# A change to a kernel

A Trainium2 kernel in Tile for eight cores. Each change is traced through the code before it is run; then its result is given, and at the end why.

## The inputs

From the reference program:

~~~python
D_MODEL = 1024
BATCH = 1
SEQ = 2048
DEPTH = 1
CHUNK = 64
CONV_A_GROUPS = 8
CONV_A_GROUP_DIM = D_MODEL // 16
CONV_A_DIM = CONV_A_GROUPS * CONV_A_GROUP_DIM
CONV_A_WIDTH = 3
DN_HEADS = 4
DN_HEAD_DIM = D_MODEL // 8
DN_DIM = DN_HEADS * DN_HEAD_DIM
DN_CONV_WIDTH = 4
MIX_DIM = CONV_A_DIM + DN_DIM
IN_PROJ_DIM = 3 * CONV_A_DIM + 4 * DN_DIM + 2 * DN_HEADS
N_GROUPS = 4
EXPERTS_PER_GROUP = 8
N_EXPERTS = N_GROUPS * EXPERTS_PER_GROUP
TOP_K = 2
EXPERT_FF = D_MODEL // 2
MOE_BLOCK = 128
EPS = 1e-6
kernel_name = "hybrid_conv_deltanet_hmoe_block"
_drawn_inputs = setup_float32
def setup_float32(seed: int = 0) -> dict:
    key = jax.random.key(0)
    ks = jax.random.split(key, 18)
    f32 = jnp.float32
    def normal(k, shape, scale):
        return jax.random.normal(k, shape, f32) * scale
    def gain(k, shape):
        return 1.0 + 0.05 * jax.random.normal(k, shape, f32)
    dt = jnp.exp(jax.random.uniform(ks[7], (DEPTH, DN_HEADS), f32, math.log(1e-3), math.log(1e-1)))
    return {
        "x": normal(ks[0], (BATCH, SEQ, D_MODEL), 1.0),
        "mix_norm_g": gain(ks[1], (DEPTH, D_MODEL)),
        "w_in": normal(ks[2], (DEPTH, D_MODEL, IN_PROJ_DIM), D_MODEL ** -0.5),
        "conv_a_w": normal(ks[3], (DEPTH, CONV_A_WIDTH, CONV_A_DIM), CONV_A_WIDTH ** -0.5),
        "conv_a_norm_g": gain(ks[4], (DEPTH, CONV_A_DIM)),
        "dn_conv_w": normal(ks[5], (DEPTH, DN_CONV_WIDTH, 3 * DN_DIM), DN_CONV_WIDTH ** -0.5),
        "dn_a_log": jnp.log(jax.random.uniform(ks[6], (DEPTH, DN_HEADS), f32, 1.0, 16.0)),
        "dn_dt_bias": dt + jnp.log(-jnp.expm1(-dt)),
        "dn_norm_g": gain(ks[8], (DEPTH, DN_HEAD_DIM)),
        "w_out": normal(ks[9], (DEPTH, MIX_DIM, D_MODEL), MIX_DIM ** -0.5),
        "ffn_norm_g": gain(ks[10], (DEPTH, D_MODEL)),
        "router_group_w": normal(ks[11], (DEPTH, D_MODEL, N_GROUPS), D_MODEL ** -0.5),
        "router_expert_w": normal(ks[12], (DEPTH, D_MODEL, N_EXPERTS), D_MODEL ** -0.5),
        "w_gate": normal(ks[13], (DEPTH, N_EXPERTS, D_MODEL, EXPERT_FF), D_MODEL ** -0.5),
        "w_up": normal(ks[14], (DEPTH, N_EXPERTS, D_MODEL, EXPERT_FF), D_MODEL ** -0.5),
        "w_down": normal(ks[15], (DEPTH, N_EXPERTS, EXPERT_FF, D_MODEL), EXPERT_FF ** -0.5),
        "final_norm_g": gain(ks[16], (D_MODEL,)),
    }
def setup_float32(seed=0):
    import zlib
    import numpy as np
    out = dict(_drawn_inputs(seed))
    spreads = {}
    factors = {}
    for name, (base, spread) in spreads.items():
        noise = np.random.default_rng([zlib.crc32(name.encode()), seed]).standard_normal(out[name].shape)
        drawn = base * np.exp(spread * noise) if base else spread * noise
        out[name] = __import__('jax').numpy.asarray(drawn.astype(out[name].dtype))
    for name, factor in factors.items():
        out[name] = (out[name] * factor).astype(out[name].dtype)
    return out
def setup_inputs():
    return {k: jnp.asarray(v).astype(jnp.bfloat16) for k, v in setup_float32(0).items()}
~~~

## The kernel

This version passes the check below. Parts that the changes do not touch are left out, as marked.

~~~python
import ml_dtypes
import numpy as np
import concourse.bass as bass
from concourse import mybir
from concourse.libnrt import ArmIdentity
from concourse.replica_groups import get_dma_mask_from_physical
from concourse.kernels.custom_comms.mesh import tile_mesh_allgather_device, tile_mesh_einops_device
F32 = mybir.dt.float32
BF = mybir.dt.bfloat16
I32 = mybir.dt.int32
U32 = mybir.dt.uint32
AF = mybir.ActivationFunctionType
OP = mybir.AluOpType
AX = mybir.AxisListType
GROUPS = [list(range(8))]
BIG = 1.0e30
EPS = 1e-6
def input_shard_spec():
    e = ("core_a", "core_b", "hbm")
    return {
        "w_gate": (None, e, None, None),
        "w_up": (None, e, None, None),
        "w_down": (None, e, None, None),
    }
ARMS = 128
PLACE = {ArmIdentity(k, n=ARMS).logical: ArmIdentity(k, n=ARMS).pa for k in range(ARMS)}
def _route(src, dst):
    return get_dma_mask_from_physical(PLACE[src].phys % ARMS, PLACE[dst].phys % ARMS)
# ... lines 29 to 52 left out
def kernel(tc, ins, outs):
    nc = tc.nc
    out = outs[0]
    V, S, T, G = nc.vector, nc.scalar, nc.tensor, nc.gpsimd
# ... lines 57 to 69 left out
    hall = [nc.dram_tensor(f"hall{w}", [1024, 1024], BF) for w in range(2)]
    part = [nc.dram_tensor(f"part{w}", [1024 + 128, 1024], BF) for w in range(2)]
    pid = nc.sync.partition_id()
    vpid = nc.vector.partition_id()
    def row128(ap):
        return ap.rearrange("(n p) -> n p", p=128)
# ... lines 76 to 78 left out
    ):
        def ps(shape, dt=F32):
            return psp.tile(shape, dt, name="bank", tag="bank")
        onesb = keep.tile([128, 128], BF, name="onesb")
        V.memset(onesb[:], 1.0)
        identt = keep.tile([128, 131], BF, name="identt")
        G.dma_start(out=identt[:], in_=d_identb[:, :])
        identb = identt[:, 0:128]
        vecA = keep.tile([56, 128], BF, name="vecA")
# ... lines 88 to 90 left out
        xs = keep.tile([128, 2, 1024], BF, name="xs")
# ... lines 92 to 94 left out
        xh = keep.tile([3, 1024], BF, name="xh")
        nc.sync.dma_start(out=xh[:], in_=x[bass.ds((pid * 256 + 2045) % 2048, 3), :])
        core = keep.tile([128, 2], F32, name="core")
        nc.sync.dma_start(out=core[:], in_=d_core[bass.ds(pid, 1), :].to_broadcast([128, 2]))
        vecB = keep.tile([17, 128], BF, name="vecB")
# ... lines 100 to 102 left out
        eps_t = keep.tile([128, 4], F32, name="eps_t")
# ... lines 104 to 106 left out
        ones32 = keep.tile([128, 128], F32, name="ones32")
        V.memset(ones32[:], 1.0)
        sel = keep.tile([128, sel_np.shape[1]], F32, name="sel")
        ident = sel[:, 0:128]
        ucum = sel[:, 128:256]
        selb = keep.tile([128, selb_np.shape[1]], BF, name="selb")
# ... lines 113 to 117 left out
        small = keep.tile([128, small_np.shape[1]], F32, name="small")
        w_out = keep.tile([128, 8, 1024], BF, name="w_out", tag="wout")
        wr_b = keep.tile([128, 8, 36], BF, name="wr_b")
        gf8 = keep.tile([8, 128], BF, name="gf8")
        gfb = keep.tile([128, 1024], BF, name="gfb")
        gfin = keep.tile([128, 1024], BF, name="gfin")
        wmoe = {}
        def silu2(out, e, src):
            S.activation(e, src, AF.Tanh, scale=0.5)
            V.scalar_tensor_tensor(out, e, 1.0, src, OP.add, OP.mult)
        def behind(i, after, reason):
            if after is not None:
                tc.add_manual_dep(i.ins, after.ins.name, mybir.DependencyInfo(mybir.DependencyClass.Sync, mybir.DependencyReason.DATA), reason=reason)
        def load_moe(names, into=None, eng=nc.sync, after=None, **kw):
            for j, nm in enumerate(names):
                kind, m = nm[:2], int(nm[2])
                src = {"wg": "w_gate", "wu": "w_up", "wd": "w_down"}[kind]
                kt = 4 if kind == "wd" else 8
                if into is None:
                    wmoe[nm] = keep.tile([128, kt, 4096 // kt], BF, name=nm, **kw)[:]
                else:
                    wmoe[nm] = into[:, j * 4096:j * 4096 + 4096].rearrange("p (k f) -> p k f", k=kt)
                i = eng.dma_start(out=wmoe[nm], in_=ins[src][0, m].rearrange("(k p) f -> p k f", p=128))
                behind(i, after, "rows of the first wave go first")
        with tc.sbuf_pool(name="p1", bufs=1) as p1, tc.sbuf_pool(name="wk", bufs=2) as wk, tc.manual_schedule(engines={nc.scalar.engine, nc.tensor.engine, nc.sync.engine}):
            xq = p1.tile([96, 32], BF, name="xq")
            nc.sync.dma_start(out=xq[:], in_=x[bass.ds((pid * 256 + 2045) % 2048, 3), :].rearrange("r (p f) -> (r p) f", f=32))
            wba = p1.tile([128, 8, 8], BF, name="wba")
            nc.sync.dma_start(out=wba[:], in_=w_in[:, 3584:3592].rearrange("(k p) n -> p k n", p=128))
            adt = p1.tile([128, 2, 4], BF, name="adt")
# ... lines 148 to 151 left out
            zt = p1.tile([128, 1024], BF, name="zt")
            G.memset(zt[:], 0.0)
            wt = {}
            def load_w(g):
                wt[g] = keep.tile([128, 8, 512], BF, name="win", tag="win", bufs=3)
                nc.sync.dma_start(out=wt[g][:], in_=w_in[:, g * 512:(g + 1) * 512].rearrange("(k p) n -> p k n", p=128))
# ... lines 158 to 162 left out
            st = p1.tile([128, 4], F32, name="st")
            V.memset(st[:], 1.0)
            warm2 = ps([128, 512])
            junk = wk.tile([128, 1024], BF, name="junk", tag="rs")
            vT_ps = ps([128, 56], BF)
            T.transpose(vT_ps[:], vecA[:], identb[0:56, 0:56])
            vT = keep.tile([128, 56], F32, name="vT")
# ... lines 170 to 172 left out
            diagq = keep.tile([128, 4, 4, 128], BF, name="diagq", tag="x2")
            diagk = keep.tile([128, 4, 8, 128], BF, name="diagk", tag="t16")
            def diag(j, n):
                return diagq[:, j, n, :] if n < 4 else diagk[:, j, n - 4, :]
            def mk_diag(n, eng):
                for j in range(4):
                    eng.tensor_scalar(diag(j, n), identb, vT[:, 8 + j * 12 + n:9 + j * 12 + n], None, OP.mult)
            for n in (4, 5, 6, 7, 0, 1):
                mk_diag(n, G)
            hn = keep.tile([128, 2, 1024], BF, name="hn", tag="t8", bufs=1)
            hT = p1.tile([128, 8, 260], BF, name="hT")
            rh = p1.tile([128, 4], F32, name="rh")
            hmask = p1.tile([96, 3], F32, name="hmask")
# ... lines 186 to 190 left out
            jh = wk.tile([128, 1024], BF, name="jh", tag="oo")
            V.scalar_tensor_tensor(jh[:], xs[:, 1, :], 1.0, xs[:, 1, :], OP.mult, OP.mult, accum_out=st[:, 1:2])
            jq = p1.tile([96, 32], F32, name="jq")
# ... lines 194 to 213 left out
            hx = p1.tile([128, 8, 4], F32, name="hx")
            V.tensor_tensor(hx[:, :, 0:3], tph[:, :, 0:3], vT[:, 0:8].unsqueeze(2).to_broadcast([128, 8, 3]), OP.mult)
            V.scalar_tensor_tensor(hT[:, :, 0:3], hx[:, :, 0:3], core[:, 0:1], rh[:, 0:3].unsqueeze(1).to_broadcast([128, 8, 3]), OP.mult, OP.mult)
            def proj(g, m):
                pp = ps([128, 260])
                for k in range(8):
                    T.matmul(pp[:, 0:259], lhsT=wt[g][:, k, m * 128:(m + 1) * 128], rhs=hT[:, k, 0:259], start=(k == 0), stop=(k == 7))
                return pp
            qkv = p1.tile([128, 12, 256], BF, name="qkv")
            pjs = {}
            sqs = {}
            def conv_p(n):
                pjs[n] = proj(3 + n // 4, n % 4)
            def conv_cp(n):
                pp = pjs[n]
                pjs[n] = wk.tile([128, 260], BF, name="pj", bufs=4)
                S.copy(pjs[n][:, 0:259], pp[:, 0:259])
            def conv_a(n):
                conv_p(n)
                conv_cp(n)
            def conv_b(n):
                cp = ps([128, 256])
                for j in range(4):
                    T.matmul(cp[:], lhsT=diag(j, n), rhs=pjs[n][:, j:j + 256], start=(j == 0), stop=(j == 3))
                th = wk.tile([128, 260], F32, name="th", tag="th")[:, 0:256]
                silu2(qkv[:, n, :], th, cp[:])
                if n < 8:
                    sqs[n] = wk.tile([128, 256], BF, name="sq", bufs=4)
                    V.tensor_tensor(sqs[n][:], qkv[:, n, :], qkv[:, n, :], OP.mult)
            ssp = {}
            def conv_c(n):
                if n % 4 == 0:
                    ssp[n // 4] = ps([128, 2, 4])
                for t in range(2):
                    T.matmul(ssp[n // 4][:, t, n % 4:n % 4 + 1], lhsT=sqs[n][:, t * 128:(t + 1) * 128], rhs=onesb[:, 0:1], start=True, stop=True)
            sm = p1.tile([128, 24, 8], F32, name="sm")
            def col(i):
                return sm[:, i, :]
            def col3(i):
                return sm[:, i, :].rearrange("p (t h) -> p t h", t=2)
# ... lines 254 to 258 left out
            ea = p1.tile([128, 4], F32, name="ea")
# ... lines 260 to 293 left out
            def zero_part(w):
                nc.sync.dma_start(out=part[w][0:1024, :].rearrange("(t p) d -> p t d", p=128), in_=zt[:].unsqueeze(1).to_broadcast([128, 8, 1024]))
# ... lines 296 to 299 left out
            def split3(c):
                r3 = p1.tile([128, 3, 8], BF, name=f"r3_{c}")
                V.tensor_copy(r3[:, 0, :], col(c))
                V.tensor_tensor(col(tmp), col(c), r3[:, 0, :], OP.subtract)
                V.tensor_copy(r3[:, 1, :], col(tmp))
                V.tensor_tensor(r3[:, 2, :], col(tmp), r3[:, 1, :], OP.subtract)
                return r3
# ... lines 307 to 311 left out
            pxa = keep.tile([128, 4096], BF, name="pxa", tag="pxa")
            pxb = keep.tile([128, 4096], BF, name="pxb", tag="pxb")
            def sub(tl, lo, n):
                return tl[:, lo:lo + 8 * n].rearrange("p (u f) -> p u f", u=8)
            DT = sub(pxa, 3072, 128)
            D = sub(pxb, 0, 128)
# ... lines 318 to 320 left out
            kd = keep.tile([128, 8, 128], BF, name="kd", tag="t8", bufs=1)
            def bc(c, t):
                return sm[:, c, t * 4:t * 4 + 4].unsqueeze(2).to_broadcast([128, 4, 128])
            Ln_ = sub(pxa, 2048, 128)
            AT = p1.tile([128, 8, 128], BF, name="AT")
            qd = p1.tile([128, 8, 128], BF, name="qd")
            ee = p1.tile([128, 2, 4, 128], F32, name="ee", tag="t4")
# ... lines 328 to 354 left out
            def prep_k():
                S.activation(col(tmp2), col(tmp2), AF.Exp)
                V.tensor_tensor(col(skb), col(tmp2), col(beta), OP.mult)
                V.tensor_tensor(col(tmp), col(skd), col(R1c), OP.subtract)
                S.activation(col(egl), col(skd), AF.Exp)
                S.activation(col(skd), col(tmp), AF.Exp)
            def prep_kt(t):
                us = slice(t * 4, t * 4 + 4)
                kps = ps([128, 4, 128], BF)
                for h in range(4):
                    T.transpose(kps[:, h, :], qkv[:, 4 + h, t * 128:(t + 1) * 128], identb)
                V.tensor_tensor(vbk[:, us, 128:256], kps[:], bc(skb, t), OP.mult)
                V.tensor_tensor(kd[:, us, :], kps[:], bc(skd, t), OP.mult)
            def prep_v(t):
                us = slice(t * 4, t * 4 + 4)
                kps = ps([128, 4, 128], BF)
                for h in range(4):
                    T.transpose(kps[:, h, :], qkv[:, 8 + h, t * 128:(t + 1) * 128], identb)
                V.tensor_tensor(vbk[:, us, 0:128], kps[:], bc(hb, t), OP.mult)
            r2s = {}
            def prep_r_p(t):
                r2s[t] = ps([128, 4, 128])
                for h in range(4):
                    u = t * 4 + h
                    for j in range(3):
                        T.matmul(r2s[t][:, h, :], lhsT=R2s[0][:, j, u:u + 1].to_broadcast([128, 128]), rhs=identb, start=(j == 0), stop=(j == 2))
            def prep_r(t):
# ... lines 382 to 386 left out
                e2, e3 = ee[:, t], wk.tile([128, 4, 128], F32, name="e3", tag="oo")[:]
# ... lines 388 to 395 left out
            def prep_q(t):
                us = slice(t * 4, t * 4 + 4)
                tsl = slice(t * 128, (t + 1) * 128)
                qk = ps([128, 4, 128])
                for h in range(4):
                    T.matmul(qk[:, h, :], lhsT=qkv[:, 4 + h, tsl], rhs=qkv[:, h, tsl], start=True, stop=True)
                V.tensor_tensor(AT[:, us, :], qk[:], ee[:, t], OP.mult)
            z2 = p1.tile([128, 4, 256], BF, name="z2")
            def z_tile(m, pp=None):
                pp = pp or proj(6, m)
                th = wk.tile([128, 260], F32, name="th", tag="th")[:, 0:256]
                silu2(z2[:, m, :], th, pp[:, 3:259])
            fill = [lambda: z_tile(0), lambda: conv_b(8), lambda: conv_b(9), lambda: prep_kt(0), lambda: conv_b(10), lambda: prep_kt(1), lambda: conv_b(11),
                    lambda: prep_v(0), lambda: z_tile(1), lambda: prep_v(1), lambda: z_tile(2), lambda: z_tile(3)]
            def filler():
                if fill:
                    fill.pop(0)()
# ... lines 413 to 415 left out
            def halves(ap, s, odd):
                return ap.rearrange("p u (b o s) -> p u b o s", o=2, s=s)[:, :, :, 1 if odd else 0, :]
            for l in range(7):
                s = 1 << l
                if l:
                    Q = sub(pxb, 1024 + l % 3 * 1024, 128)
                    G.tensor_copy(Q, identb.unsqueeze(1).to_broadcast([128, 8, 128]))
                else:
                    Q = DT
# ... lines 425 to 440 left out
                for t in range(2):
# ... lines 442 to 448 left out
                    if l < 6:
                        p3 = ps([128, 4, 64 // s, s])
                        for h in range(4):
                            u = t * 4 + h
                            T.matmul(p3[:, h], lhsT=Q[:, u, :], rhs=halves(D[:, u:u + 1, :], s, False)[:, 0], start=True, stop=True)
                        (S.copy if l else V.tensor_copy)(halves(D[:, us, :], s, False), p3[:])
                filler()
            while fill:
                filler()
            load_w(2)
            uw = p1.tile([128, 8, 256], BF, name="uw", tag="t4b")
# ... lines 460 to 465 left out
            M0 = p1.tile([128, 4, 128], BF, name="M0")
            N0 = p1.tile([128, 4, 128], BF, name="N0")
            M1T = p1.tile([128, 4, 128], BF, name="M1T", tag="M1T")
# ... lines 469 to 481 left out
            mn = p1.tile([128, 4, 256], BF, name="mn", tag="yT")
            for h in range(4):
# ... lines 484 to 486 left out
                T.matmul(pm[:, 128:256], lhsT=kd[:, 4 + h, :], rhs=uw[:, 4 + h, 0:128], start=False, stop=True)
                (S.copy if h % 2 == 0 else V.tensor_copy)(mn[:, h, :], pm[:])
            mnall = keep.tile([128, 8, 1024], BF, name="mnall", tag="t16")
            tile_mesh_allgather_device(tc, mnall[:], mn[:].rearrange("p h f -> p (h f)"), "R p f -> S p R f", replica_groups=GROUPS)
            mnv = mnall[:].rearrange("p r (h f) -> p r h f", h=4)
            Sall = keep.tile([128, 8, 512], BF, name="Sall", tag="t8", bufs=1)
            V.memset(Sall[:, 0, :], 0.0)
            def s_step(r):
                psd = ps([128, 2, 128])
                psa = ps([128, 2, 128])
                for h in range(2, 4):
                    T.matmul(psa[:, h - 2, :], lhsT=identb, rhs=mnv[:, r, h, 128:256], start=True, stop=False)
                    T.matmul(psa[:, h - 2, :], lhsT=mnv[:, r, h, 0:128], rhs=Sall[:, r, h * 128:(h + 1) * 128], start=False, stop=True)
                for h in range(2):
                    T.matmul(psd[:, h, :], lhsT=mnv[:, r, h, 0:128], rhs=Sall[:, r, h * 128:(h + 1) * 128], start=True, stop=True)
                S.copy(Sall[:, r + 1, 256:512].rearrange("p (h f) -> p h f", h=2), psa[:])
                V.tensor_tensor(Sall[:, r + 1, 0:256].rearrange("p (h f) -> p h f", h=2), psd[:], mnv[:, r, 0:2, 128:256], OP.add)
            load_w(1)
            nc.sync.dma_start(out=w_out[:], in_=ins["w_out"][0].rearrange("(k p) n -> p k n", p=128))
# ... lines 506 to 515 left out
            vB = keep.tile([128, 17], F32, name="vB")
            V.tensor_copy(vB[:], vB_ps[:])
            yc = [p1.tile([128, 4, 128], F32, name=f"yc{t}") for t in range(2)]
            phs = {}
            def a_hc_p(m2, t, g):
                pp = ps([128, 2, 131])
                for i in range(2):
                    m = m2 * 2 + i
                    for k in range(8):
                        T.matmul(pp[:, i, :], lhsT=wt[g][:, k, m * 128:(m + 1) * 128], rhs=hT[:, k, t * 128:t * 128 + 131], start=(k == 0), stop=(k == 7))
                phs[m2, t, g] = pp
            def a_hc_v(m2, t):
                ac = wk.tile([128, 2, 131], F32, name="ac", tag="th")
                S.copy(ac[:], phs[m2, t, 2][:])
                ch = wk.tile([128, 2, 131], F32, name="ch", tag="th")
                pin(t, V.tensor_tensor(ch[:], phs[m2, t, 0][:], ac[:], OP.mult))
                for i in range(2):
                    m = m2 * 2 + i
                    if t:
                        S.activation(yc[t][:, m, :], ch[:, i, 1:129], AF.Copy, scale=vB[:, m:m + 1])
                    else:
                        V.tensor_scalar(yc[t][:, m, :], ch[:, i, 1:129], vB[:, m:m + 1], None, OP.mult)
                    for j in range(1, 3):
                        V.scalar_tensor_tensor(yc[t][:, m, :], ch[:, i, 1 + j:129 + j], vB[:, 4 * j + m:4 * j + m + 1], yc[t][:, m, :], OP.mult, OP.add)
            def a_hc(m2, t):
                a_hc_p(m2, t, 0)
                a_hc_p(m2, t, 2)
                a_hc_v(m2, t)
            def pin(t, ins):
                if t:
                    tc.keep_in_program_order(ins)
            pbs = {}
            def a_b_p(t):
                pbs[t] = ps([128, 4, 128])
                for m in range(4):
                    for k in range(8):
                        T.matmul(pbs[t][:, m, :], lhsT=wt[1][:, k, m * 128:(m + 1) * 128], rhs=hT[:, k, 3 + t * 128:131 + t * 128], start=(k == 0), stop=(k == 7))
            def a_b_v(t):
                V.tensor_tensor(yc[t][:], yc[t][:], pbs[t][:], OP.mult)
            def a_b(t):
                a_b_p(t)
                a_b_v(t)
            def rstd_bc(src, n, lhs):
                sq = wk.tile([128, 4, 128], BF, name="sqn")
                S.activation(sq[:], src, AF.Square)
                pv = ps([128, 4, 128])
                T.matmul(pv[:], lhsT=lhs, rhs=sq[:], start=True, stop=True)
                def rest():
                    rs = wk.tile([128, 4, 128], F32, name="rs", tag="rs")
                    S.activation(rs[:], pv[:], AF.Ln, scale=1.0 / n, bias=eps_t[:, 0:1])
                    S.activation(rs[:], rs[:], AF.Exp, scale=-0.5)
                    return rs
                return rest
            def a_norm(t):
                rs = rstd_bc(yc[t][:], 64.0, blkb)()
                for m in range(4):
                    V.scalar_tensor_tensor(yT[:, m, t * 128:t * 128 + 128], yc[t][:, m, :], vB[:, 12 + m:13 + m], rs[:, m, :], OP.mult, OP.mult)
            yT = p1.tile([128, 8, 256], BF, name="yT", tag="yT")
            def lnq_cols():
                S.activation(col3(lnq), ssp[0][:], AF.Ln, bias=eps_t[:, 1:2])
                V.scalar_tensor_tensor(col(R2c), col(lnq), -0.5, col(Gc), OP.mult, OP.add)
                V.tensor_scalar(col(R2c), col(R2c), float(np.log(128.0 ** -0.5)), None, OP.add)
                return split3(R2c)
            BT = p1.tile([128, 2, 4, 128], BF, name="BT")
            Sin = p1.tile([128, 4, 128], BF, name="Sin")
            b1 = p1.tile([128, 4, 128], BF, name="b1", tag="M1T")
            hg = p1.tile([128, 1], F32, name="hg")
            V.tensor_scalar(hg[:], vB[:, 16:17], 0.5, None, OP.mult)
            def map_q(t):
                pb = ps([128, 4, 128])
                for h in range(4):
                    T.matmul(pb[:, h, :], lhsT=uw[:, t * 4 + h, 128:256], rhs=AT[:, t * 4 + h, :], start=True, stop=True)
                V.tensor_tensor(b1[:] if t else BT[:, 0], qd[:, t * 4:t * 4 + 4, :], pb[:], OP.subtract)
            def map_q2():
                pc = ps([128, 4, 128])
                for h in range(4):
                    T.matmul(pc[:, h, :], lhsT=M0[:, h, :], rhs=b1[:, h, :], start=True, stop=True)
                S.copy(BT[:, 1], pc[:])
            pos = {}
            def heads(t):
                pos[t] = ps([128, 4, 128])
                for h in range(4):
                    T.matmul(pos[t][:, h, :], lhsT=uw[:, t * 4 + h, 0:128], rhs=AT[:, t * 4 + h, :], start=True, stop=False)
                    if t:
                        T.matmul(pos[t][:, h, :], lhsT=N0[:, h, :], rhs=b1[:, h, :], start=False, stop=False)
                    T.matmul(pos[t][:, h, :], lhsT=Sin[:, h, :], rhs=BT[:, t, h, :], start=False, stop=True)
            def heads_out(t, rs):
                oo = wk.tile([128, 4, 128], F32, name="oo", tag="oo")
                V.scalar_tensor_tensor(oo[:], pos[t][:], hg[:, 0:1], rs[:], OP.mult, OP.mult)
                V.tensor_tensor(yT[:, 4:8, t * 128:t * 128 + 128], oo[:], z2[:, :, t * 128:t * 128 + 128], OP.mult)
            x2 = keep.tile([128, 2, 1024], F32, name="x2", tag="x2")
            xo = {}
            def out_proj(t, nh, ks):
                fresh = (t, nh) not in xo
                if fresh:
                    xo[t, nh] = ps([128, 512])
                for k in ks:
                    T.matmul(xo[t, nh][:], lhsT=yT[:, k, t * 128:(t + 1) * 128], rhs=w_out[:, k, nh * 512:(nh + 1) * 512], start=(fresh and k == ks[0]), stop=(not fresh and k == ks[-1]))
                if not fresh:
                    V.tensor_tensor(x2[:, t, nh * 512:(nh + 1) * 512], xo[t, nh][:], xs[:, t, nh * 512:(nh + 1) * 512], OP.add)
            st2 = keep.tile([128, 2], F32, name="st2")
            gfT = keep.tile([128, 8], F32, name="gfT")
            wr = keep.tile([128, 8, 36], F32, name="wr")
            lg = keep.tile([128, 2, 40], F32, name="lg")
            metaA = [keep.tile([128, 8, 4], F32, name=f"metaA{w}") for w in range(2)]
            def route_w():
                gps2 = ps([128, 128], BF)
                T.transpose(gps2[:, 0:8], gf8[:], identb[0:8, 0:8])
                V.tensor_copy(gfT[:], gps2[:, 0:8])
                V.tensor_tensor(wr[:], wr_b[:], gfT[:].unsqueeze(2).to_broadcast([128, 8, 36]), OP.mult)
                V.memset(lg[:], -BIG)
            def route(t, xT, junk2, pool):
                for kh in range(2):
# ... lines 629 to 631 left out
                    if kh == 0:
                        V.tensor_copy(xT[:, kh * 4:kh * 4 + 4, :], tp[:])
                    else:
                        S.copy(xT[:, kh * 4:kh * 4 + 4, :], tp[:])
                yield
# ... lines 637 to 645 left out
                meta = pool.tile([128, 4], F32, name="meta", bufs=1)
                m8 = pool.tile([128, 8], F32, name="m8", bufs=1)
                i8 = pool.tile([128, 8], U32, name="i8", bufs=1)
                sc = pool.tile([128, 8], F32, name="sc", bufs=1)
# ... lines 650 to 653 left out
                eg = pool.tile([128, 4], F32, name="eg", bufs=1)
                S.activation(eg[:], lg[:, t, 0:4], AF.Exp, bias=sc[:, 1:2], accum_out=sc[:, 2:3])
                ml = pool.tile([128, 32], F32, name="ml", bufs=1)
                V.tensor_scalar(ml[:], small[:, 48:80], sc[:, 0:1], -BIG, OP.not_equal, OP.mult)
                V.tensor_tensor(ml[:], ml[:], lg[:, t, 8:40], OP.add)
                v8 = pool.tile([128, 8], F32, name="v8", bufs=1)
                j8 = pool.tile([128, 8], U32, name="j8", bufs=1)
# ... lines 661 to 665 left out
                V.tensor_copy(meta[:, 0:2], j8[:, 0:2])
                V.tensor_scalar(sc[:, 6:7], sc[:, 5:6], 1.0, sc[:, 2:3], OP.add, OP.mult)
                V.reciprocal(meta[:, 2:3], sc[:, 6:7])
                V.tensor_tensor(meta[:, 3:4], meta[:, 2:3], sc[:, 5:6], OP.mult)
                tile_mesh_einops_device(tc, metaA[t][:], meta[:], repeat="R p f -> S p R f", replica_groups=GROUPS, stream="meta")
                yield
            def send(t):
                h2 = xs[:, t, :]
                tc.keep_in_program_order(V.scalar_tensor_tensor(h2, x2[:, t, :], st2[:, t:t + 1], gfb[:], OP.mult, OP.mult))
                tile_mesh_einops_device(tc, hall[t][:, :].rearrange("(r p) d -> p r d", r=8), h2, repeat="R p d -> S p R d", replica_groups=GROUPS, stream="h")
            npass = keep.tile([1, 2], I32, name="npass")
            rows = keep.tile([1, 2], I32, name="rows")
            first = {}
            def slots(w, pool):
                mv = metaA[w][:].rearrange("p r f -> p f r")
                le = pool.tile([128, 2, 8], F32, name="le", bufs=1)
                first[w] = V.tensor_scalar(le[:], mv[:, 0:2, :], core[:, 1:2], None, OP.subtract)
                eq = pool.tile([128, 2, 4, 8], F32, name="eq", **({"tag": "sq", "bufs": 4} if pool is wk else {"bufs": 1}))
                for m in range(4):
                    V.tensor_scalar(eq[:, :, m, :], le[:], float(m), None, OP.is_equal)
                eqf = eq[:].rearrange("p c m r -> p c (m r)")
                msk = pool.tile([128, 32], BF, name="msk", bufs=1)
                V.tensor_tensor(msk[:], eqf[:, 0, :], eqf[:, 1, :], OP.add)
                pr = ps([128, 64])
                T.matmul(pr[:, 0:32], lhsT=ustrb, rhs=msk[:], start=True, stop=True)
                T.matmul(pr[:, 32:64], lhsT=onesb[:], rhs=msk[:], start=True, stop=True)
                tot = pool.tile([128, 2, 32], F32, name="tot", **({"tag": "sq", "bufs": 4} if pool is wk else {"bufs": 1}))
                V.tensor_copy(tot[:].rearrange("p a f -> p (a f)"), pr[:])
                inc = pool.tile([128, 32], F32, name="inc", bufs=1)
                V.tensor_tensor_scan(inc[:], small[:, 0:32], tot[:, 1, :], 0.0, OP.mult, OP.add)
                rk = pool.tile([128, 32], F32, name="rk", bufs=1)
                V.tensor_tensor(rk[:], inc[:], tot[:, 1, :], OP.subtract)
                V.tensor_tensor(rk[:], rk[:], tot[:, 0, :], OP.add)
                rsel = pool.tile([128, 2, 32], F32, name="rsel", **({"tag": "sq", "bufs": 4} if pool is wk else {"bufs": 1}))
                V.tensor_tensor(rsel[:], eqf, rk[:].unsqueeze(1).to_broadcast([128, 2, 32]), OP.mult)
                rc = keep.tile([128, 2, 8], F32, name=f"rc{w}")
                V.tensor_reduce(rc[:], rsel[:].rearrange("p c (m r) -> p c r m", m=4), AX.X, OP.add)
                ghi = pool.tile([128, 2, 8], BF, name="ghi", bufs=1)
                V.tensor_copy(ghi[:], mv[:, 2:4, :])
                glo = pool.tile([128, 2, 8], F32, name="glo", bufs=1)
                V.tensor_tensor(glo[:], mv[:, 2:4, :], ghi[:], OP.subtract)
                rv = keep.tile([128, 16, 4, 4], BF, name=f"rv{w}")
                for c in range(2):
                    for f, src in enumerate((small[:, 32:40], small[:, 40:48], ghi[:, c, :], glo[:, c, :])):
                        V.tensor_tensor(rv[:, c * 8:c * 8 + 8, f, :], eq[:, c, :, :].rearrange("p m r -> p r m"), src.unsqueeze(2).to_broadcast([128, 8, 4]), OP.mult)
                used = pool.tile([1, 4], F32, name="used", bufs=1)
                V.tensor_scalar(used[:], inc[0:1].rearrange("p (m r) -> p m r", r=8)[:, :, 7], 128.0, -1.0, OP.min, OP.add)
                V.tensor_scalar(used[:], used[:], 0.0, None, OP.max)
                usei = pool.tile([1, 4], I32, name="usei", bufs=1)
                V.tensor_copy(usei[:], used[:])
                for m in range(1, 4):
                    V.tensor_scalar(usei[:, m:m + 1], usei[:, m:m + 1], 7 * m, None, OP.logical_shift_left)
                V.tensor_tensor(usei[:, 0:2], usei[:, 0:2], usei[:, 2:4], OP.bitwise_or)
                V.tensor_tensor(rows[:, w:w + 1], usei[:, 0:1], usei[:, 1:2], OP.bitwise_or)
                cmx = pool.tile([128, 1], F32, name="cmx", bufs=1)
                V.tensor_reduce(cmx[:], inc[:].rearrange("p (m r) -> p m r", r=8)[:, :, 7], AX.X, OP.max)
                over = pool.tile([128, 7], F32, name="over", bufs=1)
                V.tensor_scalar(over[:], small[:, 33:40], cmx[:, 0:1], None, OP.is_lt)
                ovs = pool.tile([128, 1], F32, name="ovs", bufs=1)
                V.tensor_reduce(ovs[:], over[:], AX.X, OP.add)
                V.tensor_copy(npass[:, w:w + 1], ovs[0:1, :])
                return rc, rv
            def table(rc, rv, ob, pool, sfx=""):
                for i in range(16):
                    V.tensor_scalar(ob[:, i, :], iotab, rc[:, i // 8, i % 8:i % 8 + 1], None, OP.is_equal)
                pi = ps([128, 4, 4])
                for i in range(16):
                    T.matmul(pi[:].rearrange("p f a -> p (f a)"), lhsT=ob[:, i, :], rhs=rv[:, i, :, :].rearrange("p f a -> p (f a)"), start=(i == 0), stop=(i == 15))
                sl = pool.tile([128, 4, 4], F32, name="sl" + sfx, bufs=1)
                V.tensor_copy(sl[:], pi[:])
                id1 = pool.tile([128, 4], F32, name="id1" + sfx, bufs=1)
                V.scalar_tensor_tensor(id1[:], sl[:, 0, :], -1.0, sl[:, 1, :], OP.add, OP.add)
                gidx = (pool if sfx == "x" else keep).tile([128, 4], I32, name="gidx" + sfx)
                V.tensor_scalar(gidx[:], id1[:], 0.0, None, OP.max)
                emp = pool.tile([128, 4], F32, name="emp" + sfx, bufs=1)
                V.tensor_scalar(emp[:], id1[:], 0.0, small[:, 80:81], OP.is_lt, OP.mult)
                sidx = (pool if sfx == "x" else keep).tile([128, 4], I32, name="sidx" + sfx)
                V.tensor_tensor(sidx[:], id1[:], emp[:], OP.add)
                gat = (pool if sfx == "x" else keep).tile([128, 4], F32, name="gat" + sfx)
                V.tensor_tensor(gat[:], sl[:, 2, :], sl[:, 3, :], OP.add)
                V.tensor_scalar(gat[:], gat[:], 0.5, None, OP.mult)
                return gidx, sidx, gat
            last = {}
            def gather(w, m, gidx, X):
                last[w] = G.indirect_dma_start(out=X, out_offset=None, in_=hall[w][:, :], in_offset=bass.IndirectOffsetOnAxis(ap=gidx[:, m:m + 1].bitcast(U32), axis=0))
                return X
# ... lines 752 to 779 left out
            late = keep.tile([128, 8192], BF, name="late", tag="t16")
            load_moe(["wu2", "wd2"], into=late)
            zero_part(1)
            scr = keep.tile([128, 4096], BF, name="scr", tag="pxb")
            xT0 = scr[:, 0:2048].bitcast(F32).rearrange("p (k f) -> p k f", k=8)
            ob0 = scr[:, 2048:4096].rearrange("p (i f) -> p i f", i=16)
            junk0 = wk.tile([128, 1024], BF, name="junk0", tag="rs")
# ... lines 787 to 799 left out
            map_q2()
            rcv0 = slots(0, wk)
            heads(1)
            rs1 = rstd_bc(pos[1][:], 128.0, onesb[:])()
            tab = [table(*rcv0, ob0, wk, "0")]
            warm3 = ps([128, 512])
            for i in range(6):
                T.matmul(warm3[:], lhsT=onesb[:], rhs=onesb[:].unsqueeze(1).to_broadcast([128, 4, 128]), start=True, stop=True)
            X0 = keep.tile([128, 4, 1024], BF, name="X0", tag="t8", bufs=1)
# ... lines 809 to 820 left out
        with tc.sbuf_pool(name="p2", bufs=1) as p2, tc.sbuf_pool(name="w2", bufs=2) as w2, tc.manual_schedule(engines={nc.scalar.engine, nc.tensor.engine, nc.gpsimd.engine}):
            shapes = {(w, m): T.shape_register(w * 4 + m) for w in range(2) for m in range(4)}
            zrow = p2.tile([1, 128], BF, name="zrow")
            G.memset(zrow[:], 0.0)
            def load_shapes(w):
                n = nc.values_load(rows[0:1, w:w + 1], engines=(nc.tensor.engine,), min_val=0, max_val=2 ** 31 - 1)
                T.move_shape([shapes[w, m] for m in range(4)], [[(1, ((n >> (7 * m)) & 127) + 1)] for m in range(4)])
            gbank = [ps([128, 4, 128]) for _ in range(4)]
            XTs = {}
            def gate_up_t(w, m, X):
                XT = w2.tile([128, 8, 128], BF, name="XT")
                for kh in range(2):
                    tp = ps([128, 4, 128], BF)
                    for k in range(4):
                        T.transpose(tp[:, k, :], X[:, (kh * 4 + k) * 128:(kh * 4 + k + 1) * 128], identb)
                    (V.tensor_copy if kh else S.copy)(XT[:, kh * 4:kh * 4 + 4, :], tp[:])
                XTs[w, m] = XT
            def gate_up(w, m, X, shape):
                def live(ap):
                    return ap.shape_from_register(shape)
                if (w, m) not in XTs:
                    gate_up_t(w, m, X)
                XT = XTs[w, m]
# ... lines 844 to 851 left out
                th = w2.tile([128, 4, 128], F32, name="th2")
                S.activation(th[:], pg[:], AF.Tanh, scale=0.5)
                V.scalar_tensor_tensor(th[:], th[:], 1.0, pg[:], OP.add, OP.mult)
                act = w2.tile([128, 4, 128], BF, name="act", bufs=3)
                V.tensor_tensor(act[:], th[:], pu[:], OP.mult)
                return act
            def down(w, m, act, sidx, gat):
                y = w2.tile([128, 1024], BF, name="y", bufs=4)
                for nh in range(2):
                    py = ps([128, 512])
                    for f in range(4):
                        T.matmul(py[:], lhsT=act[:, f, :], rhs=wmoe[f"wd{m}"][:, f, nh * 512:(nh + 1) * 512], start=(f == 0), stop=(f == 3))
                    if nh == 0:
                        S.activation(y[:, 0:512], py[:], AF.Copy, scale=gat[:, m:m + 1])
                    else:
                        V.tensor_scalar(y[:, 512:1024], py[:], gat[:, m:m + 1], None, OP.mult)
                G.indirect_dma_start(out=part[w][:, :], out_offset=bass.IndirectOffsetOnAxis(ap=sidx[:, m:m + 1].bitcast(U32), axis=0), in_=y[:], in_offset=None, compute_op=OP.add)
            def overflow(w, rc, rv):
                n = nc.values_load(npass[0:1, w:w + 1], min_val=0, max_val=7)
                with tc.If(n > 0):
                    with tc.For_i(0, n, 1):
                        V.tensor_scalar(rc[:], rc[:], -128.0, None, OP.add)
                        gi, si, ga = table(rc, rv, w2.tile([128, 16, 128], BF, name="ob", tag="ob"), w2, "x")
                        with tc.For_i(0, 4, 1) as m:
                            wgu = keep.tile([128, 2, 8, 512], BF, name="wgu", tag="wout")
                            buf = p2.tile([128, 8192], BF, name="buf", tag="finA")
                            wd = buf[:, 0:4096].rearrange("p (k f) -> p k f", k=4)
                            X = buf[:, 4096:5120]
                            XT = buf[:, 5120:6144].rearrange("p (k f) -> p k f", k=8)
                            act = buf[:, 6144:6656]
                            actT = buf[:, 6656:7168].rearrange("p (k f) -> p k f", k=4)
                            y = buf[:, 7168:8192]
                            for j, (dst, src) in enumerate(((wgu[:, 0], "w_gate"), (wgu[:, 1], "w_up"), (wd, "w_down"))):
                                nc.sync.dma_start(out=dst, in_=ins[src][0, bass.ds(m, 1)].rearrange("e (k p) f -> p (e k) f", p=128))
                            cix = w2.tile([128, 2], I32, name="cix")
                            cga = w2.tile([128, 1], F32, name="cga")
                            V.tensor_copy(cix[:, 0:1], gi[:, bass.ds(m, 1)])
                            V.tensor_copy(cix[:, 1:2], si[:, bass.ds(m, 1)])
                            V.tensor_copy(cga[:], ga[:, bass.ds(m, 1)])
                            G.indirect_dma_start(out=X, out_offset=None, in_=hall[w][:, :], in_offset=bass.IndirectOffsetOnAxis(ap=cix[:, 0:1].bitcast(U32), axis=0))
                            bk = [ps([128, 512]) for _ in range(3)]
                            tp = bk[0][:].bitcast(BF).rearrange("p (k f) -> p k f", k=8)
                            for k in range(8):
                                T.transpose(tp[:, k, :], X[:, k * 128:(k + 1) * 128], identb)
                            V.tensor_copy(XT, tp)
                            pp = bk[1:]
                            for j in range(2):
                                for k in range(8):
                                    T.matmul(pp[j][:], lhsT=XT[:, k, :], rhs=wgu[:, j, k, :], start=(k == 0), stop=(k == 7))
                            th = X.bitcast(F32)
                            S.activation(th, pp[0][:], AF.Tanh, scale=0.5)
                            V.scalar_tensor_tensor(th, th, 1.0, pp[0][:], OP.add, OP.mult)
                            V.tensor_tensor(act, th, pp[1][:], OP.mult)
                            tq = tp[:, 0:4, :]
                            for f in range(4):
                                T.transpose(tq[:, f, :], act[:, f * 128:(f + 1) * 128], identb)
                            V.tensor_copy(actT, tq)
                            for nh in range(2):
                                py = bk[1 + nh]
                                for f in range(4):
                                    T.matmul(py[:], lhsT=actT[:, f, :], rhs=wd[:, f, nh * 512:(nh + 1) * 512], start=(f == 0), stop=(f == 3))
                                V.tensor_scalar(y[:, nh * 512:(nh + 1) * 512], py[:], cga[:, 0:1], None, OP.mult)
                            G.indirect_dma_start(out=part[w][:, :], out_offset=bass.IndirectOffsetOnAxis(ap=cix[:, 1:2].bitcast(U32), axis=0), in_=y, in_offset=None, compute_op=OP.add)
            def warm(n):
                pw = ps([128, 512])
                for i in range(n):
                    T.matmul(pw[:], lhsT=onesb[:], rhs=onesb[:].unsqueeze(1).to_broadcast([128, 4, 128]), start=True, stop=True)
            rcvs = {}
            def pieces(w):
                flat = keep.tile([128, 8192], BF, name="rcv", tag=("wout", "t16")[w])
                rcvs[w] = [(o, n, flat[:, 8 * o:8 * (o + n)].rearrange("p (r d) -> p r d", r=8)) for o, n in (((0, 512), (512, 512)), ((0, 512), (512, 256), (768, 256)))[w]]
                return [rc for _, _, rc in rcvs[w]]
            def exchange(w, cc):
                incs = [cc.remote_dma_broadcast_einops(rc, part[w][0:1024, o:o + n], remote_sem=cc.sems[j], rearrange="R (S p) d -> S p R d", sizes={"p": 128}) for j, (o, n, rc) in enumerate(rcvs[w])]
                for j, (o, n, rc) in enumerate(rcvs[w]):
                    cc.wait_inc(cc.sems[j], incs[j], acquire=[rc])
            def combine(w):
                with tc.collective(replica_groups=GROUPS, shared_outs=pieces(w), sems=2, stream=f"a2a{w}") as cc:
                    exchange(w, cc)
            st3 = p2.tile([128, 4], F32, name="st3")
            def final(t):
# ... lines 933 to 935 left out
                xg = w2.tile([128, 2, 512], F32, name="xg", tag="ob")
                xgf = xg[:].rearrange("p c d -> p (c d)")
                for j, (o, n, rc) in enumerate(rcv):
                    xr = x2[:, t, o:o + n]
                    pf = ps([128, 512])
                    for r in range(8):
                        T.matmul(pf[:, 0:n], lhsT=identb, rhs=rc[:, r, :], start=(r == 0), stop=(r == 7))
                    V.tensor_tensor(xr, xr, pf[:, 0:n], OP.add)
                    junk3 = w2.tile([128, 512], BF, name="junk3", tag="th2")
                    S.activation(junk3[:, 0:n], xr, AF.Square, accum_out=st3[:, j:j + 1])
                    V.tensor_tensor(xgf[:, o:o + n], xr, gfin[:, o:o + n], OP.mult)
                V.tensor_reduce(st3[:, 3:4], st3[:, 0:len(rcv)], AX.X, OP.add)
                S.activation(st3[:, 2:3], st3[:, 3:4], AF.Ln, scale=1.0 / 1024, bias=eps_t[:, 0:1])
                S.activation(st3[:, 2:3], st3[:, 2:3], AF.Exp, scale=-0.5)
                fin = w2.tile([128, 2, 512], BF, name="fin", tag="fin")
# ... lines 951 to 953 left out
            def tail():
                finA = p2.tile([128, 2, 8, 512], BF, name="finA", tag="finA")
                dst = [[finA[:, nh] for nh in range(2)], [keep.tile([128, 8, 512], BF, name="finB", tag="win", bufs=3)[:] for nh in range(2)]]
                fins = [final(0)]
                with tc.collective(replica_groups=GROUPS, shared_outs=pieces(1) + dst[0] + dst[1], sems=7, stream="tail") as cc:
                    exchange(1, cc)
                    for t in range(2):
                        if t == 1:
                            warm(28)
                            fins.append(final(1))
                        for arm in tc.SwitchCoreId([mybir.EngineType.Pool], n=ARMS):
                            me = arm.logical % 8
                            root = arm.logical - me
                            if me:
                                to = PLACE[root]
                                for nh in range(2):
                                    cc.remote_dma(dst[t][nh][:, me, :], fins[t][:, nh], remote_sem=cc.sems[3 + 2 * t + nh], pid=to.pnc, routing_id=to.rid, dma_engine_mask=_route(arm.logical, root))
                            else:
                                for nh in range(2):
                                    cc.wait_inc(cc.sems[3 + 2 * t + nh], sum(_route(root + r, root).bit_count() for r in range(1, 8)), acquire=[dst[t][nh]])
                with tc.If(pid == 0):
                    for t in range(2):
                        ov = out[0].rearrange("(r t p) (c d) -> t c p r d", r=8, t=2, c=2)[t]
                        for nh in range(2):
                            nc.sync.dma_start(out=ov[nh, :, 0, :], in_=fins[t][:, nh])
                            nc.sync.dma_start(out=ov[nh, :, 1:8, :], in_=dst[t][nh][:, 1:8, :])
            load_shapes(0)
            xT1 = w2.tile([128, 8, 128], F32, name="xT", tag="ob")
            junk1 = w2.tile([128, 1024], BF, name="junk2", tag="fin")
            acts = {}
            rt = route(1, xT1, junk1[:], w2)
            next(rt)
            gate_up_t(0, 0, Xs[0, 0])
# ... lines 987 to 994 left out
            for i in range(8):
                w, m = seq[i]
                nxt = seq[i + 1] if i < 7 else None
                if i == 1:
                    rcv1 = slots(1, w2)
                if i == 3:
                    for j in range(2):
# ... lines 1002 to 1011 left out
                if i == 1:
                    tab.append(table(*rcv1, w2.tile([128, 16, 128], BF, name="ob", tag="ob"), w2, "1"))
                    for j in range(4):
                        Xs[1, j] = gather(1, j, tab[1][0], w2.tile([128, 1024], BF, name="X", bufs=4)[:])
                if i == 2:
                    load_shapes(1)
                    overflow(0, *rcv0)
                    overflow(1, *rcv1)
            tail()
~~~

## The check

Each version is built for the chip and then run in the instruction-level simulator with its race detector on. The run must end, and the outputs must be finite and agree with the reference within bounds. A version can fail by a data race, a semaphore race, a deadlock, NaN or inf, wrong values, a read of memory that it has not written, or a refusal by the build. The simulator fills memory that was never written with NaN and refuses most reads of bytes that still belong to an earlier tile. Tile gives a tile its slot at its first write; tiles of one tag take their slots in the order in which the code first writes them, while other ready work may be reordered; a deadlock over slots is found when the kernel is built.

## Change 1, to the kernel above

~~~diff
--- before.py
+++ after.py
@@ -673,7 +673,7 @@
                 h2 = xs[:, t, :]
                 tc.keep_in_program_order(V.scalar_tensor_tensor(h2, x2[:, t, :], st2[:, t:t + 1], gfb[:], OP.mult, OP.mult))
                 tile_mesh_einops_device(tc, hall[t][:, :].rearrange("(r p) d -> p r d", r=8), h2, repeat="R p d -> S p R d", replica_groups=GROUPS, stream="h")
-            npass = keep.tile([1, 2], I32, name="npass")
+            npass = keep.tile([1, 3], I32, name="npass")
             rows = keep.tile([1, 2], I32, name="rows")
             first = {}
             def slots(w, pool):
@@ -725,14 +725,14 @@
                 V.tensor_reduce(ovs[:], over[:], AX.X, OP.add)
                 V.tensor_copy(npass[:, w:w + 1], ovs[0:1, :])
                 return rc, rv
-            def table(rc, rv, ob, pool, sfx=""):
+            def table(rc, rv, ob, pool, sfx="", pi=None):
                 for i in range(16):
                     V.tensor_scalar(ob[:, i, :], iotab, rc[:, i // 8, i % 8:i % 8 + 1], None, OP.is_equal)
-                pi = ps([128, 4, 4])
+                pi = ps([128, 4, 4])[:] if pi is None else pi
                 for i in range(16):
-                    T.matmul(pi[:].rearrange("p f a -> p (f a)"), lhsT=ob[:, i, :], rhs=rv[:, i, :, :].rearrange("p f a -> p (f a)"), start=(i == 0), stop=(i == 15))
+                    T.matmul(pi.rearrange("p f a -> p (f a)"), lhsT=ob[:, i, :], rhs=rv[:, i, :, :].rearrange("p f a -> p (f a)"), start=(i == 0), stop=(i == 15))
                 sl = pool.tile([128, 4, 4], F32, name="sl" + sfx, bufs=1)
-                V.tensor_copy(sl[:], pi[:])
+                V.tensor_copy(sl[:], pi)
                 id1 = pool.tile([128, 4], F32, name="id1" + sfx, bufs=1)
                 V.scalar_tensor_tensor(id1[:], sl[:, 0, :], -1.0, sl[:, 1, :], OP.add, OP.add)
                 gidx = (pool if sfx == "x" else keep).tile([128, 4], I32, name="gidx" + sfx)
@@ -866,12 +866,12 @@
                     else:
                         V.tensor_scalar(y[:, 512:1024], py[:], gat[:, m:m + 1], None, OP.mult)
                 G.indirect_dma_start(out=part[w][:, :], out_offset=bass.IndirectOffsetOnAxis(ap=sidx[:, m:m + 1].bitcast(U32), axis=0), in_=y[:], in_offset=None, compute_op=OP.add)
-            def overflow(w, rc, rv):
+            def overflow(w, bk, rc, rv):
                 n = nc.values_load(npass[0:1, w:w + 1], min_val=0, max_val=7)
                 with tc.If(n > 0):
                     with tc.For_i(0, n, 1):
                         V.tensor_scalar(rc[:], rc[:], -128.0, None, OP.add)
-                        gi, si, ga = table(rc, rv, w2.tile([128, 16, 128], BF, name="ob", tag="ob"), w2, "x")
+                        gi, si, ga = table(rc, rv, w2.tile([128, 16, 128], BF, name="ob", tag="ob"), w2, "x", bk[0][:, 0:16].rearrange("p (f a) -> p f a", f=4))
                         with tc.For_i(0, 4, 1) as m:
                             wgu = keep.tile([128, 2, 8, 512], BF, name="wgu", tag="wout")
                             buf = p2.tile([128, 8192], BF, name="buf", tag="finA")
@@ -889,7 +889,6 @@
                             V.tensor_copy(cix[:, 1:2], si[:, bass.ds(m, 1)])
                             V.tensor_copy(cga[:], ga[:, bass.ds(m, 1)])
                             G.indirect_dma_start(out=X, out_offset=None, in_=hall[w][:, :], in_offset=bass.IndirectOffsetOnAxis(ap=cix[:, 0:1].bitcast(U32), axis=0))
-                            bk = [ps([128, 512]) for _ in range(3)]
                             tp = bk[0][:].bitcast(BF).rearrange("p (k f) -> p k f", k=8)
                             for k in range(8):
                                 T.transpose(tp[:, k, :], X[:, k * 128:(k + 1) * 128], identb)
@@ -1015,6 +1014,10 @@
                         Xs[1, j] = gather(1, j, tab[1][0], w2.tile([128, 1024], BF, name="X", bufs=4)[:])
                 if i == 2:
                     load_shapes(1)
-                    overflow(0, *rcv0)
-                    overflow(1, *rcv1)
+                    V.tensor_tensor(npass[:, 2:3], npass[:, 0:1], npass[:, 1:2], OP.add)
+                    some = nc.values_load(npass[0:1, 2:3], min_val=0, max_val=14)
+                    with tc.If(some > 0):
+                        bk = [ps([128, 512]) for _ in range(3)]
+                        overflow(0, bk, *rcv0)
+                        overflow(1, bk, *rcv1)
             tail()
~~~

### Trace

1. Hunks in order.
   - `npass` grows from `[1, 2]` to `[1, 3]` I32, 4 more bytes per partition.
   - `table` takes an optional `pi` access pattern. Without it, `ps([128, 4, 4])[:]` is used, and the later `pi[:]` becomes `pi`.
   - `overflow` takes `bk` and passes `bk[0][:, 0:16]`, viewed as (4, 4), to `table`.
   - The line `bk = [ps([128, 512]) for _ in range(3)]` leaves the expert loop.
   - At `i == 2`, VectorE adds `npass[:, 0:1]` and `npass[:, 1:2]` into column 2. `some` is loaded from it, and an outer `tc.If(some > 0)` creates three tiles of tag "bank" and holds both `overflow` calls.

2. `npass` column 2. Its only writer is `V.tensor_tensor(npass[:, 2:3], npass[:, 0:1], npass[:, 1:2], OP.add)`, and its only reader is the `values_load` on the next line. Column 0 is written in `slots(0, wk)`, before this phase. Column 1 is written in `slots(1, w2)`, called at `i == 1`. Both precede `i == 2` in the code. VectorE is not among the engines of the second `manual_schedule`, so its work may be reordered, but the add reads both columns and Tile tracks reads after writes. A same-engine read after write on VectorE needs a semaphore by the Trainium skill, in its VectorE page; Tile emits it. No uninitialised byte is read.

3. Is the add legal and exact? All three operands are I32 `[1, 1]` in SBUF on partition 0, so the two inputs start in the same quadrant. Each column counts how many of seven thresholds `cmx` exceeds, so it is 0 to 7 and the sum 0 to 14. That fits `max_val=14`, and a sum this small is exact. Does `some` guard the right event? With (0, 0) the sum is 0 and neither inner `If` would have run. With (0, 1) the sum is 1, the outer body runs, the first inner `If` is skipped and the second runs. With (7, 7) it is 14. The condition equals the OR of the inner ones, since no term is negative.

4. The ordinary calls to `table`, suffix "0" and "1", pass five arguments, so `pi` is None and becomes an access pattern over a fresh tile. `pi.rearrange("p f a -> p (f a)")` gives `[128, 16]` and `V.tensor_copy(sl[:], pi)` copies `[128, 4, 4]`. These are the same bytes and shapes as the old `pi[:]`. The conditional expression evaluates `ps` only when `pi` is None, so the overflow call takes no extra bank.

5. Shapes in the overflow call. `bk[0]` is `[128, 512]` F32, one 2 KiB bank; columns 0 to 15 split into (4, 4) and merge back to 16 contiguous columns. For each pass 16 matmuls accumulate there, `start` on `i == 0` and `stop` on 15. The first clears the bank's written-bits, so nothing left by transposes is added. The count of 16 equals the depth of `rv`, `[128, 16, 4, 4]`. The output is F32 and SBUF feeds the operands, as TensorE requires.

6. Does sharing `bk[0]` destroy a live value? First trip of the pass loop: the matmuls write `pi`, `V.tensor_copy(sl[:], pi)` reads it, and `gi`, `si`, `ga` derive from `sl`. Then the expert loop with m = 0 writes transposes over the bank as `tp`. Those TensorE writes follow the VectorE read through the tile's tracked accesses, and nothing reads `pi` later. For m = 1 to 3, `tp` is read into `XT`, then `tq` is written over its first four blocks and read into `actT`. At the next trip the bank is overwritten after `V.tensor_copy(actT, tq)`. The default loop edge drains all engines and runs barriers, so the earlier trip's read is finished.

7. `bk[1]` and `bk[2]` across trips. They hold gate and up products, are read by the activation and by two VectorE operations, then are rewritten by the down projection with `start=(f == 0)` and read by `V.tensor_scalar(y[...])`. At m = 1 the gate matmul starts afresh after the back-edge barrier. From `overflow(0, ...)` to `overflow(1, ...)` the same tiles persist, and the first access of each in the second call is a fresh write. No value needs to cross, so skipping the first inner `If` leaves nothing unwritten for the second to read.

8. Does PSUM have room? `gbank` takes four tiles of tag "bank". PSUM has 8 banks; the line that sets the pool's `bufs` is left out. The old body first wrote one `pi` and then three `bk` tiles in each `overflow`, so three were alive together in the expert loop, with `pi` dead after `sl`. The new body writes only three in all. The peak is three, never above the old one, and no other `ps` call is reached inside the outer block.

9. Could slots deadlock? The tile calls stand in the outer `If`, but the first writes stand deeper: `bk[0]` in the pass loop and `bk[1]`, `bk[2]` in the expert loop of `overflow(0)`. The last accesses lie in `overflow(1)`. A predecessor in those slots must be released by instructions earlier in the code; the old first writes also stood in those loops, at the same place, with the same earlier users. So acquisition needs nothing later than itself. Release depends on all accessors, and the last accessor is inside the outer block, before any later "bank" tile is written. The open point is how slot bookkeeping treats a tile first written in one nested block and used again in a sibling. The printed code does not settle it, and the Trainium skill does not say.

10. Other slots inside the block: `wgu` (tag "wout"), `buf` (tag "finA"), and in `w2` `ob`, `cix`, `cga` and the tiles that `table` makes with suffix "x" are still created in the loops. Later users `rcv` of tag "wout" and `finA` still come after in code order. `rcv0` and `rcv1` are passed by star, so `overflow(0, bk, *rcv0)` binds `rc` and `rv` correctly.

11. Control values. `some` is loaded with no `engines` argument, as `n` is, so engines entering the block hold it. The inner loads now run only inside the outer block and precede their own `If`. The nest becomes If, If, For, For, with one more register value; the original nest was one level shallower. No hand-written semaphore is touched. The lines removed carried no wait of their own.

12. Does the block run here? A wave has 1024 rows with two experts each over 32 experts, a mean of 64 per expert against 128 slots. The random router makes an excess unlikely, so the outer `If` is most likely skipped at run time and only building it matters.

13. Weighing. Values, ordering by tracked tiles, bank capacity and operand rules all close. The riskiest new access is the matmul into `bk[0]` inside the nested loops, reused across two conditional blocks. It closes on data by `start=(i == 0)` and on capacity by dropping the separate `pi`. What remains is a possible build-time slot deadlock over tiles spanning sibling blocks, which no printed line shows. The forecast is that the version passes.

Verdict before the run: it passes the check (chance of passing: 67 in 100).

### Result

The version passed the check.

## Why change 1 passed

A near version deadlocked:

~~~text
concourse.bass_interp.DeadlockException: Deadlock detected!
Tile bank_2534 (needed by I-2488, BassTileConditionalBlock from kernel.py::1020) is waiting for a slot of tag 'bank' (without tag= or offset=, a tile's tag is its name) of pool 'ps' (bufs=8); only 4 of that tag's slots are held (by bank_1838, bank_1839, bank_1840, bank_1841), but this control-flow block can't start until as many are free as its body uses.
If the tiles on a line above must be live at the same time, raise bufs= for their tag or give some of them another tag.
Core 0, ins I-2789, InstMatmult from kernel.py::835 deadlocked waiting for instruction I-2535, InstMatmult from kernel.py::733 to start in instruction I-2789
[cut]
~~~

From that version to this one:

~~~diff
--- before.py
+++ after.py
@@ -726,12 +726,12 @@
                 V.tensor_copy(npass[:, w:w + 1], ovs[0:1, :])
                 return rc, rv
-            def table(rc, rv, ob, pool, sfx=""):
+            def table(rc, rv, ob, pool, sfx="", pi=None):
                 for i in range(16):
                     V.tensor_scalar(ob[:, i, :], iotab, rc[:, i // 8, i % 8:i % 8 + 1], None, OP.is_equal)
-                pi = ps([128, 4, 4])
+                pi = ps([128, 4, 4])[:] if pi is None else pi
                 for i in range(16):
-                    T.matmul(pi[:].rearrange("p f a -> p (f a)"), lhsT=ob[:, i, :], rhs=rv[:, i, :, :].rearrange("p f a -> p (f a)"), start=(i == 0), stop=(i == 15))
+                    T.matmul(pi.rearrange("p f a -> p (f a)"), lhsT=ob[:, i, :], rhs=rv[:, i, :, :].rearrange("p f a -> p (f a)"), start=(i == 0), stop=(i == 15))
                 sl = pool.tile([128, 4, 4], F32, name="sl" + sfx, bufs=1)
-                V.tensor_copy(sl[:], pi[:])
+                V.tensor_copy(sl[:], pi)
                 id1 = pool.tile([128, 4], F32, name="id1" + sfx, bufs=1)
                 V.scalar_tensor_tensor(id1[:], sl[:, 0, :], -1.0, sl[:, 1, :], OP.add, OP.add)
@@ -867,10 +867,10 @@
                         V.tensor_scalar(y[:, 512:1024], py[:], gat[:, m:m + 1], None, OP.mult)
                 G.indirect_dma_start(out=part[w][:, :], out_offset=bass.IndirectOffsetOnAxis(ap=sidx[:, m:m + 1].bitcast(U32), axis=0), in_=y[:], in_offset=None, compute_op=OP.add)
-            def overflow(w, rc, rv):
+            def overflow(w, bk, rc, rv):
                 n = nc.values_load(npass[0:1, w:w + 1], min_val=0, max_val=7)
                 with tc.If(n > 0):
                     with tc.For_i(0, n, 1):
                         V.tensor_scalar(rc[:], rc[:], -128.0, None, OP.add)
-                        gi, si, ga = table(rc, rv, w2.tile([128, 16, 128], BF, name="ob", tag="ob"), w2, "x")
+                        gi, si, ga = table(rc, rv, w2.tile([128, 16, 128], BF, name="ob", tag="ob"), w2, "x", bk[0][:, 0:16].rearrange("p (f a) -> p f a", f=4))
                         with tc.For_i(0, 4, 1) as m:
                             wgu = keep.tile([128, 2, 8, 512], BF, name="wgu", tag="wout")
@@ -890,5 +890,4 @@
                             V.tensor_copy(cga[:], ga[:, bass.ds(m, 1)])
                             G.indirect_dma_start(out=X, out_offset=None, in_=hall[w][:, :], in_offset=bass.IndirectOffsetOnAxis(ap=cix[:, 0:1].bitcast(U32), axis=0))
-                            bk = [ps([128, 512]) for _ in range(3)]
                             tp = bk[0][:].bitcast(BF).rearrange("p (k f) -> p k f", k=8)
                             for k in range(8):
@@ -1019,5 +1018,6 @@
                     some = nc.values_load(npass[0:1, 2:3], min_val=0, max_val=14)
                     with tc.If(some > 0):
-                        overflow(0, *rcv0)
-                        overflow(1, *rcv1)
+                        bk = [ps([128, 512]) for _ in range(3)]
+                        overflow(0, bk, *rcv0)
+                        overflow(1, bk, *rcv1)
             tail()
~~~

The place most likely to break was the supply of PSUM slots for the new outer `tc.If(some > 0)`. The rule comes from the message: a control-flow block "can't start until as many are free as its body uses".

Pool 'ps' has `bufs=8` for tag 'bank'. The near version's run shows four slots held by `bank_1838` to `bank_1841`, likely the four tiles of `gbank`, so four remain.

In the near version each `overflow` call created its own `pi` in `table` plus `bk = [ps([128, 512]) for _ in range(3)]`. That is four tiles per call and eight tiles under the one outer block. The message prints no needed number, but waiting with only four of eight held means that more than four were asked for, which the eight tiles under the block account for. It names `bank_2534` and I-2535, the matmul at kernel.py::733, which writes `pi`.

This version creates the three tiles once, directly under the outer `If`. It passes `bk[0][:, 0:16]` to `table`, where `pi = ps([128, 4, 4])[:] if pi is None else pi` takes no further bank. Three tiles fit in four slots.

The starting kernel built the same four tiles per call, but each call had its own top-level `If`, so no block held more than four.

Sharing `bk[0]` is sound: `V.tensor_copy(sl[:], pi)` reads the table result before the transposes overwrite that bank.

On a chip. No chip run of this version is shown, and a pass in the simulator leaves that open.

The trace in hindsight. Step 8 decided it: three tiles are written in the whole outer block and no other `ps` call is reached there. It stopped short of subtracting: eight slots less the four that the message shows held leaves four, against three needed. Its other measure, "The peak is three", is not what the block waits for: by that measure the near version peaks at three as well, within the four free slots, yet it deadlocked.

Unsound: step 9 reached "So acquisition needs nothing later than itself" from first writes inside the loops. By the message the slots must be free before the outer block starts, so the conclusion holds here only because the three slots needed are free by then; the same argument would have passed the near version.

Step 9's open doubt, tiles shared across two sibling blocks, is settled for the build by the pass. Step 8 rested on a left-out line for `bufs`; the message prints 8. Step 12's likely skip of the block is an estimate, so execution of the overflow body is not shown.

To carry over. When conditional blocks are wrapped in one outer block, total the slots of each tag that the whole new body uses, at most the tag's `bufs`, and compare with the slots left free by tiles held across it that it does not use; hoisting shared tiles to the outer block can lower that total.
